# A change to a kernel

A Trainium2 kernel in Tile for eight cores. Each change is traced through the code before it is run; then its result is given, and at the end why.

## The inputs

From the reference program:

~~~python
D_MODEL = 1024
BATCH = 1
SEQ = 256
DEPTH = 1
D_MIX = D_MODEL
D_ATTN = D_MIX // 2
HEAD_DIM_ATTN = 64
N_HEADS_ATTN = D_ATTN // HEAD_DIM_ATTN
D_MLSTM = D_MIX - D_ATTN
HEAD_DIM_MLSTM = 128
N_HEADS_MLSTM = D_MLSTM // HEAD_DIM_MLSTM
IN_SPLITS = (D_ATTN, 2 * D_ATTN, 3 * D_ATTN, 3 * D_ATTN + D_MLSTM, 3 * D_ATTN + 2 * D_MLSTM,
             3 * D_ATTN + 3 * D_MLSTM, 3 * D_ATTN + 3 * D_MLSTM + N_HEADS_MLSTM)
D_IN = 3 * D_ATTN + 3 * D_MLSTM + 2 * N_HEADS_MLSTM
DILATED_BRANCHES = ((128, 1), (512, 4), (2048, 16))
MAX_WINDOW = 2048
Q_BLOCK = 128
CONV_K = 4
MLSTM_CHUNK = 64
N_EXPERTS = 32
TOP_K = 4
D_FF = D_MODEL
SWIGLU_LIMIT = 7.0
SWIGLU_ALPHA = 1.702
EXPERT_BLOCK = 128
EPS = 1e-6
kernel_name = 'hybrid_dilated_attn_mlstm_moe'
_drawn_inputs = setup_float32
def setup_float32(seed: int = 0) -> dict:
    key = jax.random.key(0)
    ks = jax.random.split(key, 20)
    def nrm(k, shape, scale):
        return scale * jax.random.normal(k, shape, jnp.float32)
    L = DEPTH
    return {
        'x': nrm(ks[0], (BATCH, SEQ, D_MODEL), 1.0),
        'norm1_g': 1.0 + nrm(ks[1], (L, D_MODEL), 0.1),
        'w_in': nrm(ks[2], (L, D_MODEL, D_IN), D_MODEL ** -0.5),
        'q_norm_g': 1.0 + nrm(ks[3], (L, HEAD_DIM_ATTN), 0.1),
        'k_norm_g': 1.0 + nrm(ks[4], (L, HEAD_DIM_ATTN), 0.1),
        'conv_w': nrm(ks[5], (L, CONV_K, D_MLSTM), CONV_K ** -0.5),
        'conv_b': nrm(ks[6], (L, D_MLSTM), 0.02),
        'w_mq': nrm(ks[7], (L, N_HEADS_MLSTM, HEAD_DIM_MLSTM, HEAD_DIM_MLSTM), HEAD_DIM_MLSTM ** -0.5),
        'w_mk': nrm(ks[8], (L, N_HEADS_MLSTM, HEAD_DIM_MLSTM, HEAD_DIM_MLSTM), HEAD_DIM_MLSTM ** -0.5),
        'b_igate': nrm(ks[9], (L, N_HEADS_MLSTM), 0.1),
        'b_fgate': jnp.linspace(3.0, 6.0, N_HEADS_MLSTM)[None, :] + nrm(ks[10], (L, N_HEADS_MLSTM), 0.1),
        'mh_norm_g': 1.0 + nrm(ks[11], (L, N_HEADS_MLSTM, HEAD_DIM_MLSTM), 0.1),
        'w_out': nrm(ks[12], (L, D_MIX, D_MODEL), D_MIX ** -0.5),
        'norm2_g': 1.0 + nrm(ks[13], (L, D_MODEL), 0.1),
        'w_router': nrm(ks[14], (L, D_MODEL, N_EXPERTS), D_MODEL ** -0.5),
        'b_router': nrm(ks[15], (L, N_EXPERTS), 0.01),
        'w_gate_up': nrm(ks[16], (L, N_EXPERTS, D_MODEL, 2 * D_FF), D_MODEL ** -0.5),
        'b_gate_up': nrm(ks[17], (L, N_EXPERTS, 2 * D_FF), 0.02),
        'w_down': nrm(ks[18], (L, N_EXPERTS, D_FF, D_MODEL), D_FF ** -0.5),
        'b_down': nrm(ks[19], (L, N_EXPERTS, D_MODEL), 0.02),
    }
def setup_float32(seed=0):
    import zlib
    import numpy as np
    out = dict(_drawn_inputs(seed))
    spreads = {}
    factors = {'b_igate': 64.0, 'b_gate_up': 5.54, 'b_down': 6.461}
    for name, (base, spread) in spreads.items():
        noise = np.random.default_rng([zlib.crc32(name.encode()), seed]).standard_normal(out[name].shape)
        drawn = base * np.exp(spread * noise) if base else spread * noise
        out[name] = __import__('jax').numpy.asarray(drawn.astype(out[name].dtype))
    for name, factor in factors.items():
        out[name] = (out[name] * factor).astype(out[name].dtype)
    return out
def setup_inputs():
    return {k: jnp.asarray(v).astype(jnp.bfloat16) for k, v in setup_float32(0).items()}
~~~

## The kernel

This version passes the check below. Parts that the changes do not touch are left out, as marked.

~~~python
import numpy as np
import ml_dtypes
import concourse.bass as bass
from concourse import mybir
BF = mybir.dt.bfloat16
F32 = mybir.dt.float32
ALU = mybir.AluOpType
ACTF = mybir.ActivationFunctionType
AX = mybir.AxisListType
EPS = 1e-6
CAP = 64
ENGINES = (mybir.EngineType.PE, mybir.EngineType.Activation, mybir.EngineType.DVE, mybir.EngineType.Pool)
XCAP = 256 - CAP
NEG = -1.0e30
BIG = 1024.0
ALLCORES = [list(range(8))]
WBUFS = 15
KS = 6
FINE = 42
def input_shard_spec():
    ax = ("core_a", "core_b", "hbm")
    return {
        "w_out": (None, None, ax[:2]),
        "w_router": (None, ax[:2], None),
        "w_gate_up": (None, ax, None, None),
        "b_gate_up": (None, ax, None),
        "w_down": (None, ax, None, None),
        "b_down": (None, ax, None),
    }
def kernel(tc, ins, outs):
    nc = tc.nc
    out = outs[0]
    slo = np.repeat(-2.0 ** -np.arange(1.0, 9.0)[:, None], 128, axis=1)
    slo_d = nc.inline_tensor(slo.astype(ml_dtypes.bfloat16), name="alibi_slopes")
    is0 = np.zeros((8, 128), np.float32)
# ... lines 36 to 47 left out
    ):
        xn = fp.tile([128, 2, 1024], BF, name="xn")
        xsrc = ins["x"][0].rearrange("(a p) d -> p a d", p=128)
        W = fp.tile([128, 8, 448], BF, name="W", tag="big8")
        w_in = ins["w_in"][0].rearrange("(kt p) c -> p kt c", p=128)
        wG = fp.tile([128, 8, 8], BF, name="wG")
        onesb = cp.tile([128, 128], BF, name="onesb")
        nc.vector.memset(onesb[:], 1.0)
        idb = cp.tile([128, 128], BF, name="idb")
        nc.vector.memset(idb[:], 1.0)
        rowsG = cp.tile([8, 128], BF, name="rowsG")
        rowsE = cp.tile([8, 128], BF, name="rowsE")
        nc.vector.memset(rowsE[:], 1.0)
        rowsR = cp.tile([1, 72], BF, name="rowsR")
# ... lines 62 to 66 left out
        wo = fp.tile([128, 8, 256], BF, name="wo")
# ... lines 68 to 83 left out
        wmq = fp.tile([128, 2, 128], BF, name="wmq")
# ... lines 85 to 87 left out
        tab = fp.tile([128, 4, 128], BF, name="tab")
# ... lines 89 to 92 left out
        def wdma(dst, src, back=3):
            d = nc.sync.dma_start(out=dst, in_=src)
            if len(stream) >= 3:
                tc.add_manual_dep(d.ins, stream[-back].ins.name,
                                  mybir.DependencyInfo(mybir.DependencyClass.Sync, mybir.DependencyReason.DATA))
            stream.append(d)
            if len(stream) >= 2 and late:
                o, i = late.pop(0)
                nc.sync.dma_start(out=o, in_=i)
        wgu, wdn = [], []
        def stream_gu(e, j):
            t = wp.tile([128, 8, 2, 256], BF, name="wt", tag="wt")
            for s in range(2):
                c0 = s * 1024 + j * 256
                src = wgu_src[e, :, c0:c0 + 256].rearrange("(kt p) f -> p kt f", p=128)
                step = 4 if 6 <= len(stream) < FINE else 8
                for k0 in range(0, 8, step):
                    wdma(t[:, k0:k0 + step, s, :], src[:, k0:k0 + step], 4 if step == 4 else 5 if FINE <= len(stream) < FINE + 2 else 3)
            wgu.append(t)
        def stream_dn(n, pr):
            t = wp.tile([128, 2, 8, 256], BF, name="wt", tag="wt")
            for h in range(2):
                src = wdn_src[2 * pr + h, :, n * 256:(n + 1) * 256].rearrange("(kt p) f -> p kt f", p=128)
                if n == 3 and pr == 1 and h == 1:
                    for i, (k0, k1) in enumerate(((0, 4), (4, 6), (6, 8))):
                        wdma(t[:, h, k0:k1], src[:, k0:k1], 3 + i)
                else:
                    wdma(t[:, h], src)
            wdn.append(t)
        rowsL = cp.tile([16, 128], BF, name="rowsL")
        nc.vector.memset(rowsL[:], 1.0)
        wr = fp.tile([128, 2, 32], BF, name="wr")
        rowR2 = cp.tile([1, 32], BF, name="rowR2")
        rowsB = cp.tile([64, 128], BF, name="rowsB")
        bd = cp.tile([128, 1024], BF, name="bd")
# ... lines 128 to 143 left out
        idf = cp.tile([128, 128], F32, name="idf")
        nc.gpsimd.tensor_copy(idf[:], idb[:])
        tri = fp.tile([128, 128], F32, name="tri")
        triT = fp.tile([128, 128], F32, name="triT")
        Li = fp.tile([128, 128], F32, name="Li")
        U = cp.tile([128, 128], BF, name="U")
# ... lines 150 to 161 left out
        dwk = fp.tile([128, 3, 128], F32, name="dwk", tag="P")
        dist, mult, tmpm = (dwk[:, i] for i in range(3))
# ... lines 164 to 167 left out
        nc.gpsimd.tensor_tensor(
            out=mult.rearrange("p (a b c) -> p a b c", a=8, b=4),
            in0=tmpm[:, 96:112].rearrange("p (b c) -> p b c", b=4).unsqueeze(1).to_broadcast([128, 8, 4, 4]),
            in1=tmpm[:, 120:124].unsqueeze(1).unsqueeze(1).to_broadcast([128, 8, 4, 4]), op=ALU.add)
        nc.gpsimd.tensor_scalar(tmpm, mult, 1.0, None, op0=ALU.add)
        nc.gpsimd.affine_select(out=tab[:, 2], in_=tmpm, compare_op=ALU.is_ge, fill=0.0, base=0,
                                pattern=[[-1, 128]], channel_multiplier=1)
        nc.gpsimd.tensor_scalar(tmpm, dist, 0.0, None, op0=ALU.is_le)
        nc.gpsimd.tensor_tensor(out=mult, in0=mult, in1=tmpm, op=ALU.add)
        nc.gpsimd.tensor_copy(tab[:, 3], mult)
        nc.gpsimd.tensor_scalar(mult, mult, 0.0, NEG, op0=ALU.is_equal, op1=ALU.mult)
        onef = cp.tile([128, 128], F32, name="onef")
        nc.vector.memset(onef[:], 1.0)
        mhalf = cp.tile([128, 8], F32, name="mhalf")
        nc.vector.memset(mhalf[:], -0.5)
        bnd = cp.tile([128, 2], F32, name="bnd")
        nc.vector.memset(bnd[:, 0:1], 7.0)
        nc.vector.memset(bnd[:, 1:2], 8.0)
        iot = cp.tile([128, CAP], F32, name="iot")
        nc.gpsimd.iota(iot[:], pattern=[[1, CAP]], base=-int(BIG), channel_multiplier=0,
                       allow_small_or_imprecise_dtypes=True)
        xm = fp.tile([128, 260], F32, name="xm")
        nc.vector.memset(xm[:, 0:4], 0.0)
        zs = fp.tile([128, 2, 258], F32, name="zs")
        nc.vector.memset(zs[:, :, 192:193], 1.0)
        nc.vector.memset(zs[:, :, 257:258], 1.0)
        mm = fp.tile([128, 2, 3], F32, name="mm")
        nc.vector.memset(mm[:], 0.0)
        def ps(shape=(128, 512), dt=F32):
            return pp.tile(list(shape), dt, name="ps", tag="f", bufs=7)
        pw = pp.tile([128, 512], F32, name="pw", tag="w", bufs=1)
        def warm(src, n=4):
            for _ in range(n):
                if src is None:
                    nc.tensor.matmul(pw[:, 0:128], onesb[:], onesb[:], start=True, stop=True)
                else:
                    nc.tensor.matmul(pw[:, 0:src.shape[-1]], onef[:], src, start=True, stop=True)
        def rsq(dst, ssq, n, k):
            nc.gpsimd.tensor_scalar(dst, ssq, 1.0 / n, EPS, op0=ALU.mult, op1=ALU.add)
            nc.gpsimd.tensor_tensor(out=dst, in0=dst, in1=mhalf[:, 0:k], op=ALU.pow)
        with tc.manual_schedule(engines={mybir.EngineType.PE, mybir.EngineType.Activation, mybir.EngineType.DVE}):
            warm(None, 12)
            pG = ps((128, 8), BF)
            nc.tensor.transpose(pG[:], rowsG[:], idb[0:8, 0:8])
            parG = cp.tile([128, 8], F32, name="parG")
            nc.scalar.copy(parG[:], pG[:])
            junk = fp.tile([128, 1024], BF, name="junk", tag="h2")
            junk2 = fp.tile([128, 1024], BF, name="junk2", tag="all2")
            ssq1 = fp.tile([128, 2], F32, name="ssq1")
            rs1 = fp.tile([128, 2], F32, name="rs1")
# ... lines 218 to 221 left out
            hhi = fp.tile([128, 8, 256], BF, name="hhi")
            hlo = fp.tile([128, 8, 256], BF, name="hlo")
# ... lines 224 to 227 left out
            def xpose(kp):
                pt = ps((128, 2, 256), BF)
                pts[kp] = pt
                for k2 in range(2):
                    kt = kp * 2 + k2
                    for a in range(2):
                        nc.tensor.transpose(pt[:, k2, a * 128:(a + 1) * 128], xn[:, a, kt * 128:(kt + 1) * 128], idb[:])
# ... lines 235 to 251 left out
            for a in range(2):
                nc.tensor.matmul(prs[:, a * 128:(a + 1) * 128], rs1[:, a:a + 1].to_broadcast([128, 128]), idf[:],
                                 start=True, stop=True)
            rsr = fp.tile([128, 256], F32, name="rsr")
# ... lines 256 to 258 left out
            par = cp.tile([128, 8], F32, name="par")
# ... lines 260 to 262 left out
            parR = cp.tile([128, 72], F32, name="parR")
            nc.scalar.copy(parR[:], pR[:])
            nc.gpsimd.tensor_scalar(tmpm, dist, par[:, 7:8], None, op0=ALU.mult)
            nc.gpsimd.affine_select(out=tab[:, 0], in_=tmpm, compare_op=ALU.is_ge, fill=NEG, base=0,
                                    pattern=[[-1, 128]], channel_multiplier=1)
            nc.gpsimd.tensor_scalar(tmpm, dist, 128.0, par[:, 7:8], op0=ALU.add, op1=ALU.mult)
            nc.gpsimd.tensor_tensor(out=tab[:, 1], in0=tmpm, in1=mult, op=ALU.add)
            def pc(i):
                return par[:, i:i + 1]
            def project(dst, a, c0, n):
                i = 0
                for kt in range(8):
                    for h in hl:
                        nc.tensor.matmul(dst[:, a], h[:, kt, a * 128:(a + 1) * 128], W[:, kt, c0:c0 + n],
                                         start=i == 0, stop=i == 15)
                        i += 1
            pz1 = ps((128, 2, 192))
            project(pz1, 0, 128, 192)
            zg = fp.tile([128, 2, 8], F32, name="zg")
# ... lines 282 to 284 left out
            gif = fp.tile([128, 2, 2], F32, name="gif")
            nc.vector.tensor_copy(gif[:, 1], zg[:, :, bass.ds(half + 4, 1)].rearrange("p a b -> p (a b)"))
            la = fp.tile([128, 2], F32, name="la")
            nc.vector.scalar_tensor_tensor(out=la[:], in0=gif[:, 1], scalar=-1.0, in1=gif[:, 1], op0=ALU.mult, op1=ALU.max)
            le = fp.tile([128, 2], F32, name="le")
            nc.scalar.activation(le[:], la[:], ACTF.Exp, scale=-1.0)
# ... lines 291 to 293 left out
            cv = fp.tile([128, 256], F32, name="cv")
            nc.vector.tensor_scalar(cv[:], xm[:, 1:257], pc(0), pc(4), op0=ALU.mult, op1=ALU.add)
            lf = fp.tile([128, 2], F32, name="lf")
            nc.vector.scalar_tensor_tensor(out=lf[:], in0=gif[:, 1], scalar=0.0, in1=le[:], op0=ALU.min, op1=ALU.subtract)
            pB = ps((128, 2))
            nc.tensor.matmul(pB[:, 0:1], Li[:], lf[:, 0:1], start=True, stop=True)
            nc.tensor.matmul(pB[:, 1:2], onef[:], lf[:, 0:1], start=True, stop=False)
            nc.tensor.matmul(pB[:, 1:2], Li[:], lf[:, 1:2], start=False, stop=True)
            def tap(j):
                nc.vector.scalar_tensor_tensor(out=cv[:], in0=xm[:, 1 + j:257 + j], scalar=pc(j), in1=cv[:],
                                               op0=ALU.mult, op1=ALU.add)
            tap(1)
            nc.vector.tensor_copy(gif[:, 0], zg[:, :, bass.ds(half, 1)].rearrange("p a b -> p (a b)"))
            ac = fp.tile([128, 2], F32, name="ac")
# ... lines 308 to 310 left out
            for a in range(2):
                nc.tensor.matmul(par_[:, a * 128:(a + 1) * 128], ac[:, a:a + 1].to_broadcast([128, 128]), idf[:],
                                 start=True, stop=True)
            tap(2)
            tap(3)
            th = fp.tile([128, 256], F32, name="th")
            nc.scalar.activation(th[:], cv[:], ACTF.Tanh, scale=0.5)
            wmqf = fp.tile([128, 2, 128], F32, name="wmqf")
# ... lines 319 to 322 left out
            qmk = fp.tile([128, 2, 256], F32, name="qmk")
# ... lines 324 to 328 left out
            am = fp.tile([128, 2, 128], F32, name="am")
            nc.vector.tensor_tensor(out=am[:], in0=par_[:].rearrange("p (a t) -> p a t", a=2),
                                    in1=tri[:].unsqueeze(1).to_broadcast([128, 2, 128]), op=ALU.add)
            nc.vector.tensor_reduce(out=mm[:, :, 1], in_=am[:], axis=AX.X, op=ALU.max)
            nc.vector.tensor_reduce(out=mm[:, 1, 2:3], in_=par_[:, 0:128], axis=AX.X, op=ALU.max)
            nM = fp.tile([128, 2], F32, name="nM")
            nc.vector.tensor_reduce(out=nM[:], in_=mm[:], axis=AX.X, op=ALU.max, negate=True)
            emt = fp.tile([128, 2], F32, name="emt")
            nc.vector.tensor_tensor(out=emt[:], in0=nM[:], in1=pB[:], op=ALU.subtract)
            nc.scalar.activation(qmk[:, 0], pqm[0][:], ACTF.Copy, scale=0.5)
            nc.scalar.activation(emt[:], emt[:], ACTF.Exp)
            nc.vector.tensor_scalar(qmk[:, 1], pqm[1][:], 0.5 * 128.0 ** -0.5, None, op0=ALU.mult)
            sq = fp.tile([128, 2, 128], F32, name="sq")
            nc.vector.tensor_tensor(out=sq[:], in0=zs[:, :, 0:128], in1=zs[:, :, 0:128], op=ALU.mult)
            rqk = fp.tile([128, 4], F32, name="rqk")
# ... lines 344 to 346 left out
            for a in range(2):
                nc.tensor.matmul(pMr[:, a], nM[:, a:a + 1].to_broadcast([128, 128]), idf[:], start=True, stop=True)
            pS = ps((128, 3, 128))
            nc.tensor.matmul(pS[:, 0:2].rearrange("p s d -> p (s d)"), qmk[:, 1, 0:128], qmk[:, 0, :], start=True, stop=True)
            nc.tensor.matmul(pS[:, 2], qmk[:, 1, 128:256], qmk[:, 0, 128:256], start=True, stop=True)
            nc.vector.tensor_tensor(out=am[:], in0=pMr[:], in1=triT[:].unsqueeze(1).to_broadcast([128, 2, 128]), op=ALU.add)
            D = fp.tile([128, 3, 128], F32, name="D")
            nc.scalar.activation(D[:, 1], pMr[:, 1], ACTF.Exp, bias=ac[:, 0:1])
            nc.scalar.activation(D[:, 0], am[:, 0], ACTF.Exp, bias=ac[:, 0:1])
            nc.scalar.activation(D[:, 2], am[:, 1], ACTF.Exp, bias=ac[:, 1:2])
            rs1h = fp.tile([128, 2], F32, name="rs1h")
            nc.vector.tensor_scalar(rs1h[:], rs1[:], 0.5, None, op0=ALU.mult)
            gqk = fp.tile([64, 1], F32, name="gqk")
            nc.vector.scalar_tensor_tensor(out=gqk[:], in0=par[0:64, 5:6], scalar=0.125, in1=par[0:64, 6:7],
                                           op0=ALU.mult, op1=ALU.mult)
            qk = fp.tile([128, 2, 2, 64], F32, name="qk")
            nc.vector.tensor_tensor(out=qk[:], in0=zs[:, :, 0:128].rearrange("p a (s d) -> p a s d", s=2),
                                    in1=rqk[:].rearrange("p (a s) -> p a s", a=2).unsqueeze(3).to_broadcast([128, 2, 2, 64]),
                                    op=ALU.mult)
            pq = ps((64, 2, 256))
# ... lines 367 to 370 left out
            all1 = fp.tile([128, 8, 256], BF, name="all1", tag="big8")
            all2 = fp.tile([128, 8, 161], F32, name="all2", tag="all2")
            alls = fp.tile([128, 8, 2], F32, name="alls")
            mine2 = fp.tile([128, 161], F32, name="mine2")
# ... lines 375 to 377 left out
            qT = fp.tile([64, 256], F32, name="qT")
            kT = fp.tile([64, 256], F32, name="kT")
# ... lines 380 to 385 left out
            nc.vector.tensor_tensor(out=zs[:, :, 193:257], in0=pz2[:, :, 0:64],
                                    in1=rs1[:].unsqueeze(2).to_broadcast([128, 2, 64]), op=ALU.mult)
            so = fp.tile([128, 2, 64], F32, name="so")
            for a in range(2):
# ... lines 390 to 394 left out
            s2 = fp.tile([128, 3, 128], F32, name="s2")
            nc.vector.tensor_tensor(out=s2[:, 0], in0=pA[:, 0], in1=tab[:, 0], op=ALU.add)
            mx = fp.tile([128, 2], F32, name="mx")
            nc.vector.tensor_reduce(out=mx[:, 0:1], in_=s2[:, 0], axis=AX.X, op=ALU.max, negate=True)
            nc.scalar.activation(s2[:, 0], s2[:, 0], ACTF.Exp, bias=mx[:, 0:1])
            nc.vector.tensor_tensor(out=s2[:, 1], in0=pA[:, 1], in1=tab[:, 1], op=ALU.add)
            nc.vector.tensor_tensor(out=s2[:, 2], in0=pA[:, 2], in1=tab[:, 0], op=ALU.add)
            nc.vector.tensor_reduce(out=mx[:, 1:2], in_=s2[:, 1:3].rearrange("p a b -> p (a b)"), axis=AX.X, op=ALU.max,
                                    negate=True)
            nc.scalar.activation(s2[:, 1:3], s2[:, 1:3], ACTF.Exp, bias=mx[:, 1:2])
            hs = fp.tile([128, 2], F32, name="hs")
# ... lines 406 to 409 left out
            rd = fp.tile([128, 2], F32, name="rd")
            dn = fp.tile([128, 2], F32, name="dn")
            P = fp.tile([128, 3, 128], F32, name="P")
            nc.vector.tensor_tensor(out=P[:, 0], in0=s2[:, 0], in1=tab[:, 2], op=ALU.mult)
            nc.vector.tensor_copy(dn[:], pN[:, :, 64])
            nc.vector.scalar_tensor_tensor(out=rd[:], in0=dn[:], scalar=-1.0, in1=dn[:], op0=ALU.mult, op1=ALU.max)
            nc.vector.tensor_tensor(out=rd[:], in0=rd[:], in1=emt[:], op=ALU.max)
            nc.vector.reciprocal(rd[:], rd[:])
            nc.vector.tensor_tensor(out=P[:, 1], in0=s2[:, 1], in1=tab[:, 3], op=ALU.mult)
# ... lines 419 to 422 left out
            PT = fp.tile([128, 3, 128], F32, name="PT")
            nc.scalar.copy(PT[:], pPT[:])
            nc.vector.tensor_scalar(so[:], so[:], 0.5, 0.5, op0=ALU.mult, op1=ALU.add)
            nc.vector.tensor_tensor(out=so[:], in0=so[:], in1=parR[:, 8:72].unsqueeze(1).to_broadcast([128, 2, 64]), op=ALU.mult)
            pO = ps((128, 2, 65))
            nc.tensor.matmul(pO[:, 0], PT[:, 0], zs[:, 0, 128:193], start=True, stop=True)
            nc.tensor.matmul(pO[:, 1], PT[:, 1], zs[:, 0, 128:193], start=True, stop=False)
            nc.tensor.matmul(pO[:, 1], PT[:, 2], zs[:, 1, 128:193], start=False, stop=True)
            mixM = fp.tile([128, 2, 64], F32, name="mixM")
            mixA = fp.tile([128, 2, 64], F32, name="mixA")
            def kp(ap):
                return ap.rearrange("q (k p) -> q p k", k=8)
            def pk(ap):
                return ap.rearrange("q (p k) -> q p k", k=8)
            mine = fp.tile([128, 4, 2, 2, 128], BF, name="mine", tag="hlo")
            def pack(mix, m):
                pmT = ps((128, 256))
                q = slice(m * 64, m * 64 + 64)
                for a in range(2):
                    nc.tensor.transpose(pmT[q, a * 128:(a + 1) * 128], mix[:, a], idf[:])
                pv = pmT[q].rearrange("p (a t) -> p a t", a=2)
                nc.scalar.copy(mine[q, 0, :, 0], pv)
                nc.vector.tensor_tensor(out=mine[q, 0, :, 1], in0=pv, in1=mine[q, 0, :, 0], op=ALU.subtract)
                mv = mine[q].rearrange("p c a h t -> p c (a h t)")
                nc.vector.tensor_copy(mv[:, 1:3], mv[:, 0:1].to_broadcast([64, 2, 512]))
                nc.scalar.copy(mv[:, 3], mv[:, 0])
            rd2 = fp.tile([128, 2], F32, name="rd2")
            nc.vector.tensor_tensor(out=rd2[:], in0=rd[:], in1=rd[:], op=ALU.mult)
            rden = fp.tile([128, 2], F32, name="rden")
            nc.vector.reciprocal(rden[:], pO[:, :, 64])
            for a in range(2):
                nc.vector.tensor_scalar(kp(mixA[:, a]), pk(pO[:, a, 0:64]), rden[:, a:a + 1], None, op0=ALU.mult)
            pack(mixA, 0)
            h2s = fp.tile([128, 2], F32, name="h2s")
            nc.vector.tensor_reduce(out=h2s[:], in_=alls[:, bass.ds(half * 2, 2), :].rearrange("p r a -> p a r"), axis=AX.X,
                                    op=ALU.add)
            nc.vector.tensor_tensor(out=h2s[:], in0=h2s[:], in1=rd2[:], op=ALU.mult)
            rsq(h2s[:], h2s[:], 128, 2)
            nc.vector.tensor_tensor(out=h2s[:], in0=h2s[:], in1=rd[:], op=ALU.mult)
            for a in range(2):
                nc.vector.scalar_tensor_tensor(out=kp(mixM[:, a]), in0=pk(pN[:, a, 0:64]),
                                               scalar=h2s[:, a:a + 1], in1=pk(so[:, a]), op0=ALU.mult, op1=ALU.mult)
            pack(mixM, 1)
            warm(D[:, 1], 12)
        inc = 0
        for m in range(2):
            inc += cc.remote_dma_broadcast_einops(
                all1[m * 64:(m + 1) * 64], mine[m * 64:(m + 1) * 64].rearrange("p c a h t -> p (c a h t)"), remote_sem=rsem1,
                rearrange="R (k p) (S f) -> S (R p) k f", sizes={"k": 8})
        cc.wait_inc(rsem1, inc, acquire=[all1[:]])
        pL = ps((128, 16), BF)
        nc.tensor.transpose(pL[:], rowsL[:], idb[0:16, 0:16])
        parL = cp.tile([128, 16], F32, name="parL")
        nc.vector.tensor_copy(parL[:], pL[:])
        pB = ps((128, 64), BF)
        nc.tensor.transpose(pB[:], rowsB[:], idb[0:64, 0:64])
        bT = cp.tile([128, 4, 2, 8], F32, name="bT")
        nc.vector.tensor_copy(bT[:].rearrange("p e s f -> p (e s f)"), pB[:])
        nc.vector.tensor_scalar(bT[:, :, 1], bT[:, :, 1], 1.0, None, op0=ALU.add)
        pbr = ps((128, 32))
        nc.tensor.matmul(pbr[:], onesb[0:1, :], rowR2[:], start=True, stop=True)
        br = cp.tile([128, 32], F32, name="br")
        nc.vector.tensor_copy(br[:], pbr[:])
        wrg = fp.tile([128, 2, 32], F32, name="wrg")
        for c in range(2):
            nc.vector.tensor_scalar(wrg[:, c], wr[:, c], parL[:, 8 + c:9 + c], None, op0=ALU.mult)
        idz = cp.tile([128, 128], BF, name="idz")
        nc.vector.tensor_scalar(idz[:], idb[:], parL[:, 10:11], None, op0=ALU.mult)
        xo = fp.tile([128, 2, 128], BF, name="xo")
        nc.gpsimd.tensor_copy(xo[:].rearrange("p c t -> p (c t)"),
                              xn[:].rearrange("p a d -> p (a d)")[:, bass.ds(odd * 1024 + half * 256, 256)])
        pxo = ps((128, 256), BF)
        for c in range(2):
            nc.tensor.transpose(pxo[:, c * 128:(c + 1) * 128], xo[:, c], idb[:])
        xoT = fp.tile([128, 256], F32, name="xoT")
        nc.scalar.copy(xoT[:], pxo[:])
        px2 = ps((128, 256))
        i = 0
        for c in range(2):
            for r in range(8):
                for h in range(2):
                    nc.tensor.matmul(px2[:, c * 128:(c + 1) * 128], wo[:, r, c * 128:(c + 1) * 128],
                                     all1[:, r, h * 128:(h + 1) * 128], start=r == 0 and h == 0, stop=r == 7 and h == 1)
        x2T = fp.tile([128, 256], F32, name="x2T")
        nc.vector.tensor_tensor(out=x2T[:], in0=px2[:], in1=xoT[:], op=ALU.add)
        sqT = fp.tile([128, 256], F32, name="sqT")
        nc.scalar.activation(sqT[:], x2T[:], ACTF.Square)
        pxT = ps((128, 256))
        for c in range(2):
            nc.tensor.transpose(pxT[:, c * 128:(c + 1) * 128], x2T[:, c * 128:(c + 1) * 128], idf[:])
        pl = ps((128, 33))
        for c in range(2):
            nc.tensor.matmul(pl[:, 0:32], x2T[:, c * 128:(c + 1) * 128], wrg[:, c], start=c == 0, stop=c == 1)
        for c in range(2):
            nc.tensor.matmul(pl[:, 32:33], sqT[:, c * 128:(c + 1) * 128], onef[:, 0:1], start=c == 0, stop=c == 1)
        nc.scalar.copy(mine2[:, 0:128].bitcast(BF), pxT[:])
        nc.vector.tensor_copy(mine2[:, 128:161], pl[:])
        inc = cc.remote_dma_broadcast_einops(all2[:], mine2[:], remote_sem=rsem2, repeat="R p f -> S p R f")
        cc.wait_inc(rsem2, inc, acquire=[all2[:]])
        cc1.__exit__(None, None, None)
        warm(x2T[:, 0:128], 8)
        a2b = all2[:].rearrange("p r f -> p (r f)").bitcast(BF).rearrange("p (r f) -> p r f", r=8)
        rs2 = cp.tile([128, 2], F32, name="rs2")
        nc.vector.tensor_reduce(out=rs2[:], in_=all2[:, :, 160].rearrange("p (c a) -> p a c", a=2), axis=AX.X, op=ALU.add)
        rsq(rs2[:], rs2[:], 1024, 2)
        lsum = fp.tile([128, 66], F32, name="lsum")
        for a in range(2):
            nc.vector.tensor_reduce(out=lsum[:, a * 33:(a + 1) * 33],
                                    in_=all2[:, :, 128:161].rearrange("p (c a) f -> p a f c", a=2)[:, a], axis=AX.X, op=ALU.add)
        lg = fp.tile([128, 2, 32], F32, name="lg")
        h2 = fp.tile([128, 2, 8, 128], BF, name="h2")
        for a in range(2):
            nc.scalar.activation(h2[:, a].rearrange("p (c j) t -> p c (j t)", j=2),
                                 a2b.rearrange("p (c a) f -> p a c f", a=2)[:, a, :, 0:256], ACTF.Copy, scale=rs2[:, a:a + 1])
        top = fp.tile([128, 2, 8], F32, name="top")
        for a in range(2):
            nc.vector.scalar_tensor_tensor(out=lg[:, a], in0=lsum[:, a * 33:a * 33 + 32], scalar=rs2[:, a:a + 1],
                                           in1=br[:], op0=ALU.mult, op1=ALU.add)
            nc.vector.max(out=top[:, a], in_=lg[:, a])
        msk = fp.tile([128, 2, 32], F32, name="msk")
        nc.vector.tensor_tensor(out=msk[:], in0=lg[:], in1=top[:, :, 3:4].to_broadcast([128, 2, 32]), op=ALU.is_ge)
        mo = cp.tile([128, 2, 4], F32, name="mo")
        mob = cp.tile([128, 2, 4], BF, name="mob")
        nc.vector.tensor_copy(mo[:], msk[:, :, bass.ds(pid * 4, 4)])
        nc.vector.tensor_copy(mob[:], mo[:])
        ppos = ps((128, 2, 4))
        nc.tensor.matmul(ppos[:, 0], U[:], mob[:, 0], start=True, stop=True)
        nc.tensor.matmul(ppos[:, 1], onesb[:], mob[:, 0], start=True, stop=False)
        nc.tensor.matmul(ppos[:, 1], U[:], mob[:, 1], start=False, stop=True)
        pcnt = ps((128, 32))
        mskb = fp.tile([128, 2, 32], BF, name="mskb")
        nc.gpsimd.tensor_copy(mskb[:], msk[:])
        for a in range(2):
            nc.tensor.matmul(pcnt[:], onesb[:], mskb[:, a], start=a == 0, stop=a == 1)
        key = cp.tile([128, 8], F32, name="key")
        nc.vector.scalar_tensor_tensor(out=key[:], in0=mo[:].rearrange("p a e -> p (a e)"), scalar=-BIG,
                                       in1=ppos[:].rearrange("p a e -> p (a e)"), op0=ALU.mult, op1=ALU.add)
        sel = cp.tile([128, 8, CAP], BF, name="sel")
        nc.vector.tensor_tensor(out=sel[:], in0=iot[:].unsqueeze(1).to_broadcast([128, 8, CAP]),
                                in1=key[:].unsqueeze(2).to_broadcast([128, 8, CAP]), op=ALU.is_equal)
        selv = sel[:].rearrange("p (a e) s -> p a (e s)", a=2)
        hg = fp.tile([128, 8, 4 * CAP], BF, name="hg", tag="hhi")
        for k in range(8):
            ph = ps((128, 4 * CAP))
            for a in range(2):
                nc.tensor.matmul(ph[:], h2[:, a, k, :], selv[:, a], start=a == 0, stop=a == 1)
            if k % 2 == 0:
                nc.scalar.activation(hg[:, k], ph[:], ACTF.Copy, scale=parL[:, k:k + 1])
            else:
                nc.vector.tensor_scalar(hg[:, k], ph[:], parL[:, k:k + 1], None, op0=ALU.mult)
        cntf = fp.tile([128, 1], F32, name="cntf")
        nc.vector.tensor_reduce(out=cntf[:], in_=pcnt[:], axis=AX.X, op=ALU.max)
        cnti = cp.tile([128, 1], mybir.dt.int32, name="cnti")
        nc.vector.tensor_copy(cnti[:], cntf[:])
        G = fp.tile([128, 2, 32], F32, name="G")
        nc.gpsimd.tensor_tensor(out=G[:], in0=lg[:], in1=top[:, :, 0:1].to_broadcast([128, 2, 32]), op=ALU.subtract)
        nc.scalar.activation(G[:], G[:], ACTF.Exp)
        nc.gpsimd.tensor_tensor(out=G[:], in0=G[:], in1=msk[:], op=ALU.mult)
        den = fp.tile([128, 2], F32, name="den")
        nc.vector.tensor_reduce(out=den[:], in_=G[:], axis=AX.X, op=ALU.add)
        nc.vector.reciprocal(den[:], den[:])
        Go = cp.tile([128, 2, 4], F32, name="Go")
        nc.vector.tensor_tensor(out=Go[:], in0=G[:, :, bass.ds(pid * 4, 4)], in1=den[:].unsqueeze(2).to_broadcast([128, 2, 4]),
                                op=ALU.mult)
        selg = cp.tile([128, 8, CAP], BF, name="selg")
        nc.gpsimd.tensor_tensor(out=selg[:], in0=sel[:],
                                in1=Go[:].rearrange("p a e -> p (a e)").unsqueeze(2).to_broadcast([128, 8, CAP]), op=ALU.mult)
        sgv = selg[:].rearrange("p (a e) s -> p a e s", a=2)
        act = fp.tile([128, 4, 8, CAP], BF, name="act", tag="hlo")
        def gate_up(e, jp):
            pgu = ps((128, 2, 4, CAP))
            for jj in range(2):
                t = wgu[e * 4 + jp * 2 + jj]
                for s in range(2):
                    for f in range(2):
                        o = pgu[:, s, jj * 2 + f]
                        for kt in range(8):
                            nc.tensor.matmul(o, t[:, kt, s, f * 128:(f + 1) * 128], hg[:, kt, e * CAP:(e + 1) * CAP],
                                             start=kt == 0, stop=kt == 7)
            gu = mp.tile([128, 2, 4 * CAP], F32, name="gu")
            nc.vector.tensor_tensor(out=gu[:].rearrange("p s (f c) -> p s f c", f=4), in0=pgu[:],
                                    in1=bT[:, e, :, jp * 4:(jp + 1) * 4].unsqueeze(3).to_broadcast([128, 2, 4, CAP]),
                                    op=ALU.add)
            nc.vector.tensor_tensor(out=gu[:], in0=gu[:], in1=bnd[:].unsqueeze(2).to_broadcast([128, 2, 4 * CAP]), op=ALU.min)
            sgm = mp.tile([128, 4 * CAP], F32, name="sgm")
            nc.scalar.activation(sgm[:], gu[:, 0], ACTF.Tanh, scale=0.851)
            nc.vector.scalar_tensor_tensor(out=gu[:, 1], in0=gu[:, 1], scalar=-6.0, in1=gu[:, 0], op0=ALU.max, op1=ALU.mult)
            nc.vector.scalar_tensor_tensor(out=act[:, e, jp * 4:(jp + 1) * 4].rearrange("p f c -> p (f c)"), in0=sgm[:],
                                           scalar=1.0, in1=gu[:, 1], op0=ALU.add, op1=ALU.mult)
        sgT = cp.tile([128, 2, 256], BF, name="sgT")
        GoT = cp.tile([128, 256], BF, name="GoT")
        nc.gpsimd.memset(GoT[:], 0.0)
        for e in range(4):
            for jp in range(2):
                gate_up(e, jp)
            if e == 1:
                for pr in range(2):
                    pT = ps((128, 256), BF)
                    for a in range(2):
                        nc.tensor.transpose(pT[:, a * 128:(a + 1) * 128],
                                            sgv[:, a, 2 * pr:2 * pr + 2].rearrange("p e s -> p (e s)"), idb[:])
                    nc.scalar.activation(sgT[:, pr], pT[:], ACTF.Copy, scale=0.5)
                pGT = ps((4, 256))
                for a in range(2):
                    nc.tensor.transpose(pGT[:, a * 128:(a + 1) * 128], Go[:, a], idf[:])
                nc.scalar.copy(GoT[0:4], pGT[:])
        fold = cp.tile([128, 64], BF, name="fold")
        nc.gpsimd.memset(fold[:], 0.0)
        with nc.allow_low_precision("0/1 entries"):
            nc.vector.tensor_reduce(out=fold[:, 0:16], in_=idf[:].rearrange("p (r a) -> p a r", a=16), axis=AX.X, op=ALU.add)
        rcvs = [fp.tile([128, 512], BF, name=f"rcv{n}", tag=("D", "P", "PT")[n]) for n in range(3)]
        rcva = [fp.tile([128, 256], BF, name=f"rcva{a}", tag=("s2", "mixA")[a]) for a in range(2)]
        ress = [fp.tile([128, 512], BF, name=f"res{n}", tag=("th", "cv", "sq")[n]) for n in range(3)]
        resa = [fp.tile([128, 256], BF, name=f"resa{a}", tag=("qk", "mine2")[a]) for a in range(2)]
        cc2 = tc.collective(replica_groups=ALLCORES, shared_outs=[t[:] for t in rcvs + rcva + ress + resa], sems=10)
        cc = cc2.__enter__()
        pos_, ys = {}, {}
        gate = cp.tile([1, 1], BF, name="gate")
        ap3 = fp.tile([128, 8 - KS, 256], BF, name="ap3", tag="qmk")
        def tokens_first():
            pT = ps((128, 8 - KS, 128), BF)
            for i in range(8 - KS):
                nc.tensor.transpose(pT[64:128, i], act[:, 3, KS + i, :], idb[:])
            aT = fp.tile([128, 8 - KS, 128], BF, name="aT", tag="wmqf")
            nc.vector.tensor_copy(aT[64:128], pT[64:128])
            for g in range((8 - KS) // 2):
                pa = ps((128, 2, 256))
                for i in range(2):
                    nc.tensor.matmul(pa[:, i], aT[64:128, g * 2 + i], sgT[64:128, 1], start=True, stop=True)
                nc.scalar.copy(ap3[:, g * 2, :], pa[:, 0])
                nc.vector.tensor_copy(ap3[:, g * 2 + 1, :], pa[:, 1])
        def down(n, pr):
            cols = slice(n * 256, (n + 1) * 256)
            if pr == 0:
                pos_[n] = [ps((128, 256)) for _ in range(2)]
                for a in range(2):
                    tt = slice(a * 128, (a + 1) * 128)
                    nc.tensor.matmul(pos_[n][a][:], GoT[:, tt], bd[:, cols], start=True, stop=False)
                    nc.tensor.matmul(pos_[n][a][:], idz[:], a2b[:, 2 * n + a, 0:256], start=False, stop=False)
                ys[n] = mp.tile([128, 2, 256], BF, name="y")
            y = ys[n]
            py = ps((128, 256))
            t = wdn[n * 2 + pr]
            last = n == 3 and pr == 1
            order = [(kt, h) for kt in range(8) for h in range(2)]
            if last:
                order = [(0, 0), (1, 0), (2, 0), (3, 0)]
                for kt in range(KS):
                    order += [(kt + 4, 0), (kt, 1)] if kt < 4 else [(kt, 1)]
            for kt, h in order:
                if last and (kt, h) == (4, 0):
                    scatter(3, 0)
                nc.tensor.matmul(py[h * 64:(h + 1) * 64, :], act[:, 2 * pr + h, kt, :], t[:, h, kt, :],
                                 start=kt == 0, stop=kt == (KS - 1 if last and h else 7))
            nc.scalar.copy(y[:, pr], py[:])
        def end_scatter():
            for kt in range(KS, 8):
                for a in range(2):
                    nc.tensor.matmul(pos_[3][a][:], ap3[:, kt - KS, a * 128:(a + 1) * 128], wdn[7][:, 1, kt, :], start=False,
                                     stop=False)
            for a in range(2):
                tt = slice(a * 128, (a + 1) * 128)
                nc.tensor.matmul(pos_[3][a][:], sgT[:, 1, tt], ys[3][:, 1], start=False, stop=True)
                snd = fp.tile([128, 256], BF, name=f"snda{a}", tag=("xoT", "mixM")[a])
                (nc.vector.tensor_copy, nc.scalar.copy)[a](snd[:], pos_[3][a][:])
                inc = cc.remote_dma_broadcast_einops(rcva[a][:], snd[:], remote_sem=cc.sems[6 + a],
                                                     rearrange="R (S a) f -> S (R a) f")
                cc.wait_inc(cc.sems[6 + a], inc, acquire=[rcva[a][:]])
        def end_finish():
            for a in range(2):
                pf = ps((64, 256))
                nc.tensor.matmul(pf[:], fold[:], rcva[a][:], start=True, stop=True)
                fin = fp.tile([16, 256], BF, name=f"fina{a}", tag=("zs", "so")[a])
                (nc.scalar.copy, nc.vector.tensor_copy)[a](fin[:], pf[0:16])
                inc = cc.remote_dma_broadcast_einops(resa[a][:], fin[:], remote_sem=cc.sems[8 + a],
                                                     repeat="R a f -> S (R a) f")
                cc.wait_inc(cc.sems[8 + a], inc, acquire=[resa[a][:]])
        def end_store():
            for a in range(2):
                (nc.scalar, nc.sync)[a].dma_start(out=out[0][a * 128:(a + 1) * 128, 768:1024], in_=resa[a][:])
        def scatter(n, pr):
            for a in range(2):
                nc.tensor.matmul(pos_[n][a][:], sgT[:, pr, a * 128:(a + 1) * 128], ys[n][:, pr], start=False, stop=pr == 1)
            if pr == 0:
                return
            snd = fp.tile([128, 2, 256], BF, name="snd", tag=("am", "x2T", "sqT")[n])
            nc.vector.tensor_copy(snd[:, 0], pos_[n][0][:])
            nc.scalar.copy(snd[:, 1], pos_[n][1][:])
            if n == 0:
                nc.gpsimd.tensor_copy(gate[0:1], wdn[7][0:1, 0, 0, 0:1])
            inc = cc.remote_dma_broadcast_einops(rcvs[n][:], snd[:].rearrange("p a c -> p (a c)"), remote_sem=cc.sems[2 * n],
                                                 rearrange="R (S a) f -> S (R a) f")
            cc.wait_inc(cc.sems[2 * n], inc, acquire=[rcvs[n][:]])
        def finish(n, rcv):
            pf = ps((64, 512))
            nc.tensor.matmul(pf[:], fold[:], rcv[:], start=True, stop=True)
            fin = fp.tile([16, 512], BF, name="fin", tag=("qT", "kT", "rsr")[n])
            (nc.vector.tensor_copy, nc.scalar.copy, nc.vector.tensor_copy)[n](fin[:], pf[0:16])
            inc = cc.remote_dma_broadcast_einops(ress[n][:], fin[:], remote_sem=cc.sems[2 * n + 1],
                                                 repeat="R a f -> S (R a) f")
            cc.wait_inc(cc.sems[2 * n + 1], inc, acquire=[ress[n][:]])
            return ress[n]
        def store(n, res):
            (nc.sync, nc.scalar, nc.sync)[n].dma_start(
                out=out[0].rearrange("(a p) d -> p a d", p=128)[:, :, n * 256:(n + 1) * 256],
                in_=res[:].rearrange("p (a c) -> p a c", a=2))
        with tc.manual_schedule(engines={mybir.EngineType.PE, mybir.EngineType.Activation, mybir.EngineType.DVE,
                                         mybir.EngineType.Pool}):
            down(0, 0)
            down(0, 1)
            scatter(0, 0)
            for n in range(1, 4):
                down(n, 0)
                scatter(n - 1, 1)
                if n == 2:
                    tokens_first()
                down(n, 1)
                if n < 3:
                    scatter(n, 0)
            finish(0, rcvs[0])
            end_scatter()
            for n in range(1, 3):
                finish(n, rcvs[n])
            end_finish()
            for n in range(3):
                store(n, ress[n])
            end_store()
        cc2.__exit__(None, None, None)
        def tmp(shape, dt, name):
            return wp.tile(shape, dt, name=name, tag="wt")
        def overflow():
            iotx = tmp([128, XCAP], F32, "iotx")
            nc.gpsimd.iota(iotx[:], pattern=[[1, XCAP]], base=CAP - int(BIG), channel_multiplier=0,
                           allow_small_or_imprecise_dtypes=True)
            ovf = tmp([128, 2, 1024], F32, "ovf")
            nc.vector.memset(ovf[:], 0.0)
            hx = XCAP // 2
            for e in range(4):
                sx = tmp([128, 2, 2, XCAP], BF, "sx")
                for a in range(2):
                    nc.vector.tensor_scalar(sx[:, 0, a], iotx[:], key[:, a * 4 + e:a * 4 + e + 1], None, op0=ALU.is_equal)
                    nc.vector.tensor_scalar(sx[:, 1, a], iotx[:], key[:, a * 4 + e:a * 4 + e + 1], Go[:, a, e:e + 1],
                                            op0=ALU.is_equal, op1=ALU.mult)
                hx_ = tmp([128, 8, XCAP], BF, "hgx")
                for k in range(8):
                    ph = ps((128, XCAP))
                    for a in range(2):
                        nc.tensor.matmul(ph[:], h2[:, a, k, :], sx[:, 0, a], start=a == 0, stop=a == 1)
                    nc.vector.tensor_scalar(hx_[:, k], ph[:], parL[:, k:k + 1], None, op0=ALU.mult)
                sgx = tmp([hx, 2, 256], BF, "sgx")
                for g in range(2):
                    pT = ps((hx, 256), BF)
                    for a in range(2):
                        nc.tensor.transpose(pT[:, a * 128:(a + 1) * 128], sx[:, 1, a, g * hx:(g + 1) * hx], idb[:])
                    nc.scalar.activation(sgx[:, g], pT[:], ACTF.Copy, scale=0.5)
                ax_ = tmp([128, 8, XCAP], BF, "actx")
                for j in range(4):
                    t = tmp([128, 8, 2, 256], BF, "wx")
                    for s in range(2):
                        c0 = s * 1024 + j * 256
                        nc.gpsimd.dma_start(out=t[:, :, s, :],
                                          in_=wgu_src[e, :, c0:c0 + 256].rearrange("(kt p) f -> p kt f", p=128))
                    gux = tmp([128, 2, 2, XCAP], F32, "gux")
                    for s in range(2):
                        for f in range(2):
                            o = ps((128, XCAP))
                            for kt in range(8):
                                nc.tensor.matmul(o[:], t[:, kt, s, f * 128:(f + 1) * 128], hx_[:, kt], start=kt == 0,
                                                 stop=kt == 7)
                            fi = j * 2 + f
                            nc.vector.tensor_scalar(gux[:, s, f], o[:], bT[:, e, s, fi:fi + 1], bnd[:, s:s + 1], op0=ALU.add,
                                                    op1=ALU.min)
                    sgm = tmp([128, 2, XCAP], F32, "sgmx")
                    nc.scalar.activation(sgm[:], gux[:, 0], ACTF.Tanh, scale=0.851)
                    nc.vector.scalar_tensor_tensor(out=gux[:, 1], in0=gux[:, 1], scalar=-6.0, in1=gux[:, 0], op0=ALU.max,
                                                   op1=ALU.mult)
                    nc.vector.scalar_tensor_tensor(out=ax_[:, j * 2:j * 2 + 2], in0=sgm[:], scalar=1.0, in1=gux[:, 1],
# ... lines 800 to 841 left out
        load = nc.values_load(cnti[0:1, 0:1], min_val=0, max_val=256, engines=ENGINES)
        with tc.If(load > CAP, preferred_fallthrough_block=False):
            overflow()
~~~

## The check

Each version is built for the chip and then run in the instruction-level simulator with its race detector on. The run must end, and the outputs must be finite and agree with the reference within bounds. A version can fail by a data race, a semaphore race, a deadlock, NaN or inf, wrong values, a read of memory that it has not written, or a refusal by the build. The simulator fills memory that was never written with NaN and refuses most reads of bytes that still belong to an earlier tile. Tile gives a tile its slot at its first write; tiles of one tag take their slots in the order in which the code first writes them, while other ready work may be reordered; a deadlock over slots is found when the kernel is built.

## Change 1, to the kernel above

~~~diff
--- before.py
+++ after.py
@@ -603,7 +603,7 @@
             nc.vector.tensor_tensor(out=gu[:].rearrange("p s (f c) -> p s f c", f=4), in0=pgu[:],
                                     in1=bT[:, e, :, jp * 4:(jp + 1) * 4].unsqueeze(3).to_broadcast([128, 2, 4, CAP]),
                                     op=ALU.add)
-            nc.vector.tensor_tensor(out=gu[:], in0=gu[:], in1=bnd[:].unsqueeze(2).to_broadcast([128, 2, 4 * CAP]), op=ALU.min)
+            nc.gpsimd.tensor_tensor(out=gu[:], in0=gu[:], in1=bnd[:].unsqueeze(2).to_broadcast([128, 2, 4 * CAP]), op=ALU.min)
             sgm = mp.tile([128, 4 * CAP], F32, name="sgm")
             nc.scalar.activation(sgm[:], gu[:, 0], ACTF.Tanh, scale=0.851)
             nc.vector.scalar_tensor_tensor(out=gu[:, 1], in0=gu[:, 1], scalar=-6.0, in1=gu[:, 0], op0=ALU.max, op1=ALU.mult)
~~~

### Trace

1. The diff has one hunk, inside `gate_up(e, jp)`. The clamp `tensor_tensor(out=gu[:], in0=gu[:], in1=bnd[:]..., op=ALU.min)` moves from `nc.vector` to `nc.gpsimd`. It touches `gu` (pool `mp`, [128, 2, 256] F32) and `bnd` (pool `cp`, [128, 2] F32). No tag, shape, index or PSUM tile changes.

2. Is any operand in PSUM, which GpSimd cannot reach? `gu = mp.tile([128, 2, 4 * CAP], F32, name="gu")` comes from `mp`. PSUM tiles here come from `pp`. The `mp` declaration lies in lines 36 to 47, which are left out. However, `mp` also gives `y`, a BF tile used as a matmul moving operand in `scatter`: `ys[n][:, pr]`. A moving operand is read from SBUF, so `mp` is SBUF. The PSUM source `pgu` is read only by the preceding add, which stays on `nc.vector`. `bnd` from `cp` sits beside `idb`, also a matmul operand, so it is SBUF as well.

3. Is the instruction form legal on GpSimd? The operands are F32, F32 and F32. Shapes: `gu[:]` is [128, 2, 256]; `bnd[:].unsqueeze(2).to_broadcast([128, 2, 256])` has step 0 in the last dimension, with the same count. The printed kernel already runs `nc.gpsimd.tensor_tensor` with a broadcast `in1`: `G` minus `top[:, :, 0:1].to_broadcast([128, 2, 32])`, and `selg` with `unsqueeze(2).to_broadcast([128, 8, CAP])`. The op `ALU.min` appears nowhere on gpsimd in the printed part; add, mult, subtract and pow do. The Trainium skill's GPSIMD page names elementwise add/mul/max as work that GpSimd does about two times slower, and states no rule against min. A refusal of min is possible in principle but nothing printed supports it.

4. Values: `min(gu, bnd)` gives gate min 7 and up min 8 in F32. The result of a minimum needs no rounding, so both engines give the same finite number. The following max with -6.0 and the Tanh see the same data.

5. Ordering for e=0, jp=0. DVE add writes `gu`; Pool min reads and writes `gu`; ACT Tanh reads `gu[:, 0]`; DVE reads `gu[:, 1]` and `gu[:, 0]` and writes `gu[:, 1]`. Is each pair waited for? `gate_up` runs after the first manual block has ended at `warm(D[:, 1], 12)` and before the second one opens, so scheduling is automatic there. Tile tracks RAW, WAR and WAW on tile accesses and emits the semaphores: DVE to Pool, Pool to ACT, Pool to DVE. The Pool instruction works elementwise in place, each core on its own 16 partitions, so no core reads another's output.

6. `bnd` is written by two `nc.vector.memset` calls on columns 0 and 1, long before. The new Pool read gets a tracked dependency on both. Columns 0:1 and 1:2 cover all of [128, 2], so no NaN bytes are read.

7. Slot cycle: `gu` and `sgm` rotate over the `mp` bufs, and the count is not printed. At e=0, jp=0 the first writer of `gu` is still the DVE add, and the first writer of `sgm` is still ACT. The releases depend on the same final readers, the last DVE instruction writing `act`. At the middle trip e=2, jp=0 and the last trip e=3, jp=1 the same holds. So the allocation order is unchanged even with bufs=1.

8. Could Pool wait on something that waits for `gate_up`? Pool work in program order nearby: `mskb`, `G` twice, `selg`, `memset(GoT)`, then the mins, then `memset(fold)`. `selg` needs `Go`, which needs DVE `den`, which needs ACT Exp of `G`. None of these needs `act` or `gu`. The `sgT` transposes at e=1 need `selg`; PE then proceeds to the e=2 gate_up. No edge runs backwards from Pool's mins to these. Pool-issued remote sends for `cc2` come later; before them `cc.wait_inc(rsem2, ...)` has been traced already, with `all2` acquired.

9. Second manual block: it names Pool among its engines and contains `nc.gpsimd.tensor_copy(gate[0:1], wdn[7]...)`. Its order within the block is unchanged. The mins precede it, and `down(0, 0)` reads `act[:, 0..1]`, which needs only the mins of e=0 and e=1. `down(0, 1)` needs e=3 on PE; Pool's first blocking work in the block, the send after `scatter(0, 1)`, comes after that in program order. No circle appears.

10. Shared port: a DVE instruction with two SBUF inputs, or in a 2-port mode, makes Pool wait for that instruction, and the reverse. That is a lock held for one instruction and costs time only. The quadrant hang rule needs inputs starting in different quadrants; all start at partition 0. Removing a DVE instruction between the add and the `scalar_tensor_tensor` leaves the latter waiting on Pool's semaphore.

11. The weight DMA stream is issued from `nc.sync` and chained among its own DMAs. `wt` slots are released by PE reads, later in time if Pool is slower, but never in another order. `overflow` is partly left out; its printed clamp stays on `nc.vector` and is not touched.

12. Weighing: no fault is found. The riskiest new access is the Pool in-place min on `gu` between two DVE instructions and an ACT read; it is closed by Tile's tracking of `gu` outside the manual blocks. What remains is a possible refusal of min on Pool, which nothing printed shows. The forecast is a pass, probably slower.

Verdict before the run: it passes the check (chance of passing: 87 in 100).

### Result

The version was refused by the build.

~~~text
AssertionError: tensor_tensor on nc.gpsimd: min with in0 dt.float32, in1 dt.float32 and out dt.float32 has no Pool-engine datapath: with a floating-point out the Pool engine runs only pow, or add, subtract and mult on floating-point inputs (neuron-cc: NCC_IBIR766 "the Pool engine only supports pow/add/subtract/mult for float TensorTensor", or NCC_IXCG966 / NCC_IXCG083 when in0 is a 32- or 64-bit integer); use nc.vector.tensor_tensor
~~~

## Trying a fix

The message refuses a `tensor_tensor` on `nc.gpsimd` with op min and `in0`, `in1` and `out` all dt.float32: with a floating-point output, Pool runs only pow, add, subtract and mult in that form. The changed clamp in `gate_up` is exactly this: `gu` is F32, `bnd` is F32, and the op is `ALU.min`. The moved line therefore sets off the fault while the kernel is built. A repair has to supply a clamp on Pool in another form. `bnd[:, 0:1]` holds 7.0 and `bnd[:, 1:2]` holds 8.0, each constant over partitions, so two `nc.gpsimd.tensor_scalar` instructions with immediates, one per half of `gu`, compute the same minimum. Returning the line to `nc.vector` would undo the change. The other printed Pool `tensor_tensor` calls use only permitted ops.

~~~diff
--- before.py
+++ after.py
@@ -604,5 +604,6 @@
                                     in1=bT[:, e, :, jp * 4:(jp + 1) * 4].unsqueeze(3).to_broadcast([128, 2, 4, CAP]),
                                     op=ALU.add)
-            nc.gpsimd.tensor_tensor(out=gu[:], in0=gu[:], in1=bnd[:].unsqueeze(2).to_broadcast([128, 2, 4 * CAP]), op=ALU.min)
+            nc.gpsimd.tensor_scalar(gu[:, 0], gu[:, 0], 7.0, None, op0=ALU.min)
+            nc.gpsimd.tensor_scalar(gu[:, 1], gu[:, 1], 8.0, None, op0=ALU.min)
             sgm = mp.tile([128, 4 * CAP], F32, name="sgm")
             nc.scalar.activation(sgm[:], gu[:, 0], ACTF.Tanh, scale=0.851)
~~~

The refused form is gone; the message names only `tensor_tensor`, and the kernel already runs `nc.gpsimd.tensor_scalar` with F32 operands and `is_le` and `is_equal`. Both halves receive the same bounds as before, and Tile tracks each in-place write of `gu` against the DVE add, the Tanh and the later DVE reads. No tile or slot is added. The main new risk is that min is refused in this form too, which is less likely than acceptance. Chance of passing: 88 in 100.

The patched version was refused by the build.

~~~text
(Matmult: I-672)Source Kernel "test_kernel:timed_kernel"File "kernel.py",line 442 [INTERNAL_ERROR] [NCC_IBIR151] PSUM partition on transpose matrix multiplication outputs must be 0, got partition 64 instead! - Please open a support ticket at https:/issues/new. You may also be able to obtain more information using the 'XLA_IR_DEBUG' and 'XLA_HLO_DEBUG' environment variables.
~~~

### A second try, on top of the first

The run no longer shows the first message: the build accepts the Pool clamp in `tensor_scalar` form as far as the second message, which names another place. Counting from the markers, line 442 is the transpose in `pack`. For `m` = 1, `q` is `slice(64, 128)`, so `pmT[q, ...]` starts at PSUM partition 64, while the message demands 0. `tokens_first` has the same slip in `pT[64:128, i]`. Neither line belongs to the change, and the printed kernel passed with both, so why the refusal shows only now is not settled by the message. A repair can put the transposed data in partitions 64 to 127 without transpose mode. A plain matmul against `idf` or `idb` gives it, as `py[h * 64:(h + 1) * 64, :]` shows for the output start; `pT` then has to be F32.

~~~diff
--- before.py
+++ after.py
@@ -440,5 +440,5 @@
                 q = slice(m * 64, m * 64 + 64)
                 for a in range(2):
-                    nc.tensor.transpose(pmT[q, a * 128:(a + 1) * 128], mix[:, a], idf[:])
+                    nc.tensor.matmul(pmT[q, a * 128:(a + 1) * 128], mix[:, a], idf[:], start=True, stop=True)
                 pv = pmT[q].rearrange("p (a t) -> p a t", a=2)
                 nc.scalar.copy(mine[q, 0, :, 0], pv)
@@ -642,7 +642,7 @@
         ap3 = fp.tile([128, 8 - KS, 256], BF, name="ap3", tag="qmk")
         def tokens_first():
-            pT = ps((128, 8 - KS, 128), BF)
+            pT = ps((128, 8 - KS, 128))
             for i in range(8 - KS):
-                nc.tensor.transpose(pT[64:128, i], act[:, 3, KS + i, :], idb[:])
+                nc.tensor.matmul(pT[64:128, i], act[:, 3, KS + i, :], idb[:], start=True, stop=True)
             aT = fp.tile([128, 8 - KS, 128], BF, name="aT", tag="wmqf")
             nc.vector.tensor_copy(aT[64:128], pT[64:128])
~~~

Both transposes that start at partition 64 become plain matmuls, so the named rule no longer applies to them. Products with an identity keep the values, and `pT` in F32 takes 1024 bytes per partition, within one 2 KiB bank. Instruction order and slots stay. The main risk is that the printed kernel passed with these transposes: the Pool clamp may be what really makes the build fail, and a further refusal could then appear. Chance of passing: 60 in 100.

The patched version passed the check.

The run confirms the three hunks together: the Pool clamp in `tensor_scalar` form and plain matmuls in place of the two transposes (the patched version was not run on a chip). The patch cures the fault and keeps the whole clamp on Pool, as two instructions instead of one. The second message names the line in `pack`. The hunk in `tokens_first` was not tested apart from it, so the runs do not show that it was needed. The printed code shows no further place to mend.

## Why change 1 failed

The rule that decides the first refusal comes from the message: a float two-tensor op on Pool is limited to a short list of ALU ops, and min is not on it. Before the change the same expression ran on `nc.vector`, outside that rule. The Trainium skill's GPSIMD page names elementwise add/mul/max only in advising VectorE for such work; the message is about this instruction form and decides.

The second refusal has a rule of its own, as its message puts it for the transpose in `pack`: the output of that transpose-mode matmul has to start at the first PSUM partition. A plain matmul against an identity gives the same data without that mode, and the version that uses it passed. The change touched neither transpose, and the printed kernel passed the check with both. The runs therefore do not show why this refusal followed the new form of the clamp, nor that every Pool `tensor_scalar` min would meet it.

On a chip. The build refuses this version, so no program exists and nothing reaches a chip.

The trace in hindsight. Step 3 went wrong. It noted that `ALU.min` appears nowhere on gpsimd in the printed part, then set the matter aside with "nothing printed supports it". It took min to be supported from a mention of add/mul/max in a table about the choice of engine, which is not a list of the ops that Pool accepts. The printed kernel gave a hint, not proof: every float `nc.gpsimd.tensor_tensor` in it is add, mult, subtract or pow, while every printed two-tensor min or max is on `nc.vector`. That should have lowered the 87.

The trace did not look at the transposes that write at a later start partition. The change leaves them alone and the kernel above passed with them, so nothing printed called for it.

Step 9 calls the send Pool's first blocking work in the second block. In `scatter(0, 1)` the copy `nc.gpsimd.tensor_copy(gate[0:1], wdn[7][0:1, 0, 0, 0:1])` stands before the send and waits for the weights in `wdn[7]`. This does not change the result.

To carry over. When a float `tensor_tensor` is moved from `nc.vector` to `nc.gpsimd`, check its ALU op against pow, add, subtract and mult. Min is refused by the build in that form, while a Pool `tensor_scalar` with an immediate min passed in the patched version. After a refusal is mended, expect that the next one may name lines that the change never touched.
